# Two-layer transformer trunk with gated mixing, attention and feed-forward blocks

A Trainium2 kernel in raw Bass, and a series of changes to it. Each change is traced through the code, then its result is given.

The kernel streams the projection and feed-forward weights in units of eight ticks: a queue on the sync engine loads quarters into `w_raw`, ScalarE rounds each tick into `w_hi`, VectorE stores the rounding residue in `w_lo`, and TensorE sums three kinds of float32r product per tick from the split weights and split activations. The ring of `w_hi` and `w_lo` has four slots, kept in step by `hi_ready`, `lo_ready` and `pe_ticks`. Work on the results, such as norms, gating, softmax and squared ReLU, is slotted between ticks on ScalarE and VectorE, with GPSIMD raising variances to the power -0.5. In layer 0 a spatial gate multiplies TensorE's mix with `uT` in scratch columns of `tmp` (the view `junk`), and the product is split into `hid_hi` and `hid_lo` for the output projection. Ordering between engines is by explicit semaphores.

## The inputs

The reference program's inputs, by name, type and shape:

~~~text
x: float32 [1, 256, 2048]
norm_pre_mix: float32 [2, 2048]
norm_post_mix: float32 [2, 2048]
norm_pre_ffn: float32 [2, 2048]
norm_post_ffn: float32 [2, 2048]
ab_w_in: float32 [1, 2048, 5120]
sgu_ln_g: float32 [1, 1024]
sgu_ln_b: float32 [1, 1024]
sgu_w: float32 [1, 8, 128, 128]
sgu_b: float32 [1, 8, 128]
ab_w_out: float32 [1, 2048, 2048]
sb_w_in: float32 [1, 2048, 6144]
sb_w_out: float32 [1, 2048, 2048]
ffn_w1: float32 [2, 2048, 8192]
ffn_w2: float32 [2, 8192, 2048]
~~~

## The kernel

This version passes the check below. Parts that the changes do not touch are left out, as marked.

~~~python
from contextlib import ExitStack
import numpy as np
import concourse.bass as bass
from concourse import mybir
F32 = mybir.dt.float32
F32R = mybir.dt.float32r
ALU = mybir.AluOpType
ACT = mybir.ActivationFunctionType
AX = mybir.AxisListType
P = 128
T = 256
TB = T // P
D = 2048
KT = D // P
NC = 512
TICKS = KT // 2
QUARTERS = 4
RING = 4
A_W = D // 2
GROUPS = A_W // P
LAYERS = 2
DFF = 4 * D
FGROUPS = DFF // D
HG = 4
L0_HEADS = 8
L1_GROUPS = 4
SCALE = float(P) ** -0.5
RMS_EPS = 1e-6
LN_EPS = 1e-5
TRI = 3 * P
FAR = 1e30
ROW_HALVES = [(b, slice(h * D // 2, (h + 1) * D // 2)) for b in range(TB) for h in range(2)]
WARM_UP = 8
X_PARTS = 4
U_IN0, U_OUT0, U_FFN0, U_IN1, U_OUT1, U_FFN1, UNITS = 0, 10, 14, 46, 58, 62, 94
OUT_ORDER = ([(u, s) for u in range(3) for s in range(6)] + [(u, s) for u in range(3) for s in (6, 7)]
             + [(3, s) for s in range(8)])
OUT_BUF = [0, 1, 2, 0]
OUT_POST = {20: 0, 22: 1, 24: 2}
# ... lines 40 to 51 left out
def trunk_kernel(nc, x_in, pre_mix, post_mix, pre_ffn, post_ffn, ab_w_in, ln_g, ln_b, sgu_w, sgu_b,
                 ab_w_out, sb_w_in, sb_w_out, ffn_w1, ffn_w2, shapes, out):
    ctx = ExitStack()
    with ctx:
        def sb(name, shape, dt=F32):
            return ctx.enter_context(nc.sbuf_tensor(name, shape, dt))
        def sem(name):
            return ctx.enter_context(nc.semaphore(name))
# ... lines 60 to 63 left out
        hid_hi = sb("hid_hi", [P, KT, T], F32R)
        hid_lo = sb("hid_lo", [P, KT, T], F32R)
        w_raw = sb("w_raw", [P, QUARTERS, 4, NC])
        w_hi = sb("w_hi", [P, RING, 2, NC], F32R)
# ... lines 68 to 70 left out
        gpre = sb("gpre", [P, 4 * KT])
        qT = sb("qT", [P, HG, T])
        kT = sb("kT", [P, HG, T])
        v_sb = sb("v_sb", [P, TB, NC])
        sgu_wT = sb("sgu_wT", [P, GROUPS, P])
        sgu_bb = sb("sgu_bb", [P, GROUPS, P])
        zs = sb("zs", [P, HG, TRI])
        tmp = sb("tmp", [P, HG, TRI])
        ssy = sb("ssy", [P, TB, 4])
        ssx = sb("ssx", [P, TB, 2])
        rst = sb("rst", [P, 10])
        neg_half = sb("neg_half", [P, 2])
        warm = sb("warm", [P, 2])
        rs_bc = sb("rs_bc", [P, T])
        bn = sb("bn", [P, TB, 2, 6])
        bna = sb("bna", [P, TB, 2])
        mx = sb("mx", [P, 2, HG])
        den = sb("den", [P, 2, HG])
        rden = sb("rden", [P, 2, HG])
        ps = ctx.enter_context(nc.psum_tensor("ps", [P, 8, 512], F32))
        ident, suffix, minus_ones = (cst[:, i * P:(i + 1) * P] for i in range(3))
        far_c, count_c, mask_c = (cst[:, 3 * P + i * TRI:3 * P + (i + 1) * TRI] for i in range(3))
        va_n = y_sb[:, 0, :].rearrange("p (b c) -> p b c", b=TB)
        uT = y_sb[:, 1, :].rearrange("p (f t) -> p f t", t=T)
        sgu_nat = v_sb[:, :, :].rearrange("p b (g j) -> p (b g) j", j=P)
        gain_rows = tmp[0:4 * KT, HG - 1, 0:P]
        relu_t, sq_t = qT, kT
        junk = tmp[:, 0:HG, :].rearrange("p h c -> p (h c)")
        junk_x = zs[:, 0:HG, :].rearrange("p h c -> p (h c)")
        rs_rep = junk[:, 0:T].rearrange("p (b j) -> p b j", b=TB)
        rs_tiles = rs_bc[:, :].unsqueeze(1).broadcast_to([P, HG, T])
        lng_b, lnb_b = gpost[:, 0:A_W], gpost[:, A_W:D]
        def bank2(b):
            return ps[:, 2 * b:2 * b + 2, :]
        def bank2_tiles(b):
            return bank2(b).rearrange("p b (f t) -> p (b f) t", t=T)
        s_x = [sem(f"s_x{i}") for i in range(3)]
        s_id = sem("s_id")
        s_cst = sem("s_cst")
        s_ones = sem("s_ones")
        s_row0 = sem("s_row0")
        s_rows = sem("s_rows")
        s_sguw = sem("s_sguw")
        s_sgub = sem("s_sgub")
        raw_landed = [sem(f"raw_landed{i}") for i in range(QUARTERS)]
        s_w0 = sem("s_w0")
        s_gp = sem("s_gp")
        s_out = sem("s_out")
        hi_ready = sem("hi_ready")
        lo_ready = sem("lo_ready")
        pe_ticks = sem("pe_ticks")
        s_block0 = sem("s_block0")
        post_done = sem("post_done")
        act_post = sem("act_post")
        s_tril = sem("s_tril")
        s_half = sem("s_half")
        s_warm = sem("s_warm")
        s_mean = sem("s_mean")
        s_pow = sem("s_pow")
        s_prepT = sem("s_prepT")
        s_prep = sem("s_prep")
        s_ssx = sem("s_ssx")
        s_ssy = sem("s_ssy")
        s_yg = sem("s_yg")
        s_ysum = sem("s_ysum")
        s_yl = sem("s_yl")
        s_xupd = sem("s_xupd")
        s_dve = sem("s_dve")
        s_rep = sem("s_rep")
        s_rt = sem("s_rt")
        s_tr = sem("s_tr")
        s_ehi = sem("s_ehi")
        s_elo = sem("s_elo")
        s_y0 = sem("s_y0")
        f_relu, f_sq, f_hi = sem("f_relu"), sem("f_sq"), sem("f_hi")
        s_ln = sem("s_ln")
        s_mix, s_gate, s_ghi, s_glo = sem("s_mix"), sem("s_gate"), sem("s_ghi"), sem("s_glo")
        s_sgt = sem("s_sgt")
        s_sc = sem("s_sc")
        s_zs = sem("s_zs")
        s_sm = sem("s_sm")
        s_ex = sem("s_ex")
        s_pn = sem("s_pn")
        s_pT = sem("s_pT")
        s_pc = sem("s_pc")
        s_ab = sem("s_ab")
        s_sp = sem("s_sp")
        s_S = sem("s_S")
        s_e = sem("s_e")
        s_a = sem("s_a")
        s_o = sem("s_o")
        s_ohi = sem("s_ohi")
        s_olo = sem("s_olo")
        block = ctx.enter_context(nc.Block())
        @block.sync
        def _(sp):
            def load_quarter(u, q, w, k0, col):
                if not (isinstance(u, int) and u == 0):
                    sp.wait_ge(lo_ready, 8 * u + (2 * q - 6))
                src = w[bass.ds(k0 + 4 * P * q, 4 * P), bass.ds(col, NC)].rearrange("(k p) n -> p k n", p=P)
                sp.dma_start(w_raw[:, q, :, :], src).then_inc(raw_landed[q], 16)
            def load_unit(u, w, k0, col):
                for q in range(QUARTERS):
                    load_quarter(u, q, w, k0, col)
            def load_out(u0, w):
                at = 0
                for u, s in OUT_ORDER:
                    if s % 2 == 0:
                        sp.wait_ge(lo_ready, 8 * u0 + 2 * at - 6)
                        src = w[4 * P * (s // 2):4 * P * (s // 2 + 1), u * NC:(u + 1) * NC]
                        sp.dma_start(w_raw[:, at % 4, :, :], src.rearrange("(k p) n -> p k n", p=P)
                                     ).then_inc(raw_landed[at % 4], 16)
                        at += 1
            def load_gain(gain, layer, free_after):
                sp.wait_ge(post_done, free_after)
                sp.dma_start(gpost[:, :], gain[layer:layer + 1, :].partition_broadcast(P)
                             ).then_inc(s_gp, 16)
            def load_ffn(u0, layer):
                w1, w2 = ffn_w1[layer], ffn_w2[layer]
# ... lines 190 to 200 left out
            def load_x(i, cols):
                sp.dma_start(x_sb[:, :, cols], x_in[0][:, cols].rearrange("(b p) d -> p b d", p=P)
                             ).then_inc(s_x[i], 16)
            def load_first(i, signal):
                src = ab_w_in[0][2 * P * i:2 * P * (i + 1), 2 * NC:3 * NC]
                sp.dma_start(w_raw[:, 0, 2 * i:2 * i + 2, :], src.rearrange("(k p) n -> p k n", p=P)
                             ).then_inc(signal, 16)
# ... lines 208 to 242 left out
        def _(pool):
            nc.gpsimd.memset(rs_bc[:, :], 0.0).then_inc(s_warm, 1)
            nc.gpsimd.memset(neg_half[:, :], -0.5).then_inc(s_half, 1)
            pool.wait_ge(s_half, 1)
            done = 0
            def power(cols):
                nonlocal done
                done += 1
                pool.wait_ge(s_mean, done)
                nc.gpsimd.tensor_tensor(rst[:, cols], rst[:, cols], neg_half[:, 0:cols.stop - cols.start], ALU.pow
                                        ).then_inc(s_pow, 1)
            rs_y0, rs_y1, rs_x, rs_ln = slice(2, 3), slice(3, 4), slice(6, 8), slice(8, 10)
# ... lines 255 to 267 left out
        def _(act):
            def conv(u, t):
                if isinstance(u, int) and 8 * u + t == 0:
                    act.wait_ge(s_w0, 16)
                else:
                    act.wait_ge(raw_landed[t // 2], 16 * (u + 1))
                if not (isinstance(u, int) and 8 * u + t < RING):
                    act.wait_ge(pe_ticks, 8 * u + (t - RING + 1))
                h = 2 * (t % 2)
                nc.scalar.activation(w_hi[:, t % RING, :, :], w_raw[:, t // 2, h:h + 2, :], ACT.Copy
                                     ).then_inc(hi_ready, 1)
            def conv_at(u, t):
                if t < 4:
                    conv(u, t + 4)
                elif not (isinstance(u, int) and u == UNITS - 1):
                    conv(u + 1, t - 4)
            def unit(u, post, extras=None, first=1):
                for t in range(first, TICKS):
                    for f in (extras or {}).get(t, []):
                        f()
                    conv_at(u, t)
                post()
                if not (isinstance(u, int) and u == UNITS - 1):
                    conv(u + 1, 4)
            def unit_finished(u):
                act.wait_ge(pe_ticks, 8 * u + 8)
            def nothing():
                pass
            def evacuate(k, j):
                act.wait_ge(s_tr, 8 * k + j + 1)
                b = 2 + j if j < 6 else j - 4
                for i in range(2):
                    kt = 2 * j + i
                    last = nc.scalar.activation(act_hi[:, kt, :], ps[:, b, i * T:(i + 1) * T], ACT.Copy,
                                                scale=gpre[:, k * KT + kt:k * KT + kt + 1])
                last.then_inc(s_ehi, 1)
            def fill(k, u):
                for j in range(8):
                    if k == 0 or 2 <= j < 5:
                        conv(u, j)
                    evacuate(k, j)
                    if k == 0 and j >= 4:
                        squares_x_half(k, j - 4)
                    elif k and j in (3, 4):
                        squares_x_half(k, j - 1)
            squares = [0, 0]
            def junk_free():
                for semaphore, n in zip((s_ssx, s_ssy), squares):
                    if n:
                        act.wait_ge(semaphore, n)
            def squares_x_half(k, i):
                b, half = ROW_HALVES[i]
                if k:
                    act.wait_ge(s_xupd, 2 * X_PARTS * (k - 1) + 2 * (i + 1))
                else:
                    for semaphore in ((s_x[2],) if i % 2 else s_x[0:2]):
                        act.wait_ge(semaphore, 16)
                junk_free()
                squares[0] += 1
                nc.scalar.activation(junk_x[:, 0:D // 2], x_sb[:, b, half], ACT.Square,
                                     accum_out=ssx[:, b, i % 2:i % 2 + 1]).then_inc(s_ssx, 1)
            def square_y(src, c, b):
                junk_free()
                squares[1] += 1
                nc.scalar.activation(junk[:, 2 * NC:3 * NC], src, ACT.Square, accum_out=ssy[:, b, c:c + 1]
                                     ).then_inc(s_ssy, 1)
            def transition(k, u, source, ready):
                for b in range(TB):
                    ready(b)
                    square_y(source[b], 3, b)
                    if k < 4:
                        if b == 0:
                            conv(u, 0)
                            conv(u, 1)
                        else:
                            squares_x_half(k, 0)
                            squares_x_half(k, 1)
                            fill(k, u)
            def l0_exp(grp):
                act.wait_ge(s_sm, 4 * grp + 4)
                nc.scalar.activation(zs[:, :, :], zs[:, :, :], ACT.Exp).then_inc(s_ex, 1)
            def l0_copy_pT(n):
                act.wait_ge(s_pT, n + 1)
                b = 2 * (n % 2)
                nc.scalar.activation(tmp[:, b:b + 2, :], ps[:, 6:8, 0:TRI], ACT.Copy).then_inc(s_pc, 1)
            def o_hi(n, b, tile):
                act.wait_ge(s_o, n + 1)
                nc.scalar.activation(hid_hi[:, bass.ds(tile, 2), :],
                                     ps[:, 6 + b, :].rearrange("p (h t) -> p h t", t=T), ACT.Copy).then_inc(s_ohi, 1)
            def l0_extras(grp):
                return {9: [lambda: l0_exp(grp)], 13: [lambda: l0_copy_pT(2 * grp)],
                        14: [lambda: l0_copy_pT(2 * grp + 1)],
                        15: [lambda: o_hi(2 * grp, 0, 8 + 4 * grp)],
                        17: [lambda: o_hi(2 * grp + 1, 1, 8 + 4 * grp + 2)]}
# ... lines 362 to 372 left out
            def l1_weights(b, grp):
                z = zs[:, 2 * b:2 * b + 2, :]
                act.wait_ge(s_e, 2 * grp + (b + 1))
                nc.scalar.activation(z, z, ACT.Exp).then_inc(s_a, 1)
            def l1_extras(grp):
                return {4: [lambda: l1_logs(0, grp)], 6: [lambda: l1_logs(1, grp)],
                        9: [lambda: l1_weights(0, grp)], 11: [lambda: o_hi(2 * grp + 4, 0, 4 * grp)],
                        14: [lambda: l1_weights(1, grp)], 15: [lambda: o_hi(2 * grp + 5, 1, 4 * grp + 2)]}
            def qkv_group(u, extras):
                for i in range(3):
                    unit(u + i, nothing, {t - 8 * i: f for t, f in extras.items() if 8 * i < t < 8 * i + 8})
# ... lines 384 to 388 left out
            def out_phase(u0, extras, k):
                for t in range(1, 28):
                    for f in extras.get(t, []):
                        f()
                    if t in OUT_POST:
                        act.wait_ge(pe_ticks, 8 * u0 + t)
                        sum_squares_psum(u0, OUT_POST[t])
                    conv_at(u0 + t // 8, t % 8)
                def ready(b):
                    if b == 0:
                        act.wait_ge(s_block0, k)
                    else:
                        act.wait_ge(pe_ticks, 8 * u0 + 32)
                transition(k, u0 + 4, [ps[:, b, :] for b in range(TB)], ready)
            def ffn(u0, layer):
                f0 = 16 * layer
                def up(g, jj, par):
                    u, f = u0 + 8 * g + 2 * jj + par, f0 + 4 * g + 2 * jj + par
                    def post():
                        act.wait_ge(f_relu, f + 1)
                        act.wait_ge(post_done, u)
                        nc.scalar.activation(sq_t[:, :, :], relu_t[:, :, :], ACT.Square).then_inc(f_sq, 1)
                        act.wait_ge(f_sq, f + 1)
                        nc.scalar.activation(hid_hi[:, bass.ds(8 * jj + 4 * par, 4), :], sq_t[:, :, :], ACT.Copy
                                             ).then_inc(f_hi, 1)
                    unit(u, post)
                def group_up(g):
                    with act.Fori(0, 2) as jj:
                        for par in range(2):
                            up(g, jj, par)
                with act.Fori(0, FGROUPS - 1) as g:
                    group_up(g)
                    with act.Fori(0, 2) as jj:
                        for par in range(2):
                            unit(u0 + 8 * g + 4 + 2 * jj + par, nothing)
                group_up(FGROUPS - 1)
                total = [junk[:, b * NC:(b + 1) * NC] for b in range(TB)]
                u = u0 + 8 * (FGROUPS - 1) + 4
                def ready(b, j=3):
                    act.wait_ge(s_ysum, 8 * layer + 2 * j + b + 1)
                for j in range(3):
                    def post(j=j):
                        for b in range(TB):
                            ready(b, j)
                            square_y(total[b], j, b)
                    unit(u + j, post)
                for t in range(1, 4):
                    conv_at(u + 3, t)
                transition(2 * layer + 2, u + 4, total, ready)
            def load_gain_rows(i, g, l, signal):
                act.dma_start(tmp[i * KT:(i + 1) * KT, HG - 1, 0:P], g[l].rearrange("(k p) -> k p", p=P)
                              ).then_inc(signal, 16)
            load_gain_rows(0, pre_mix, 0, s_row0)
            act.dma_start(ident, shapes[:, 0:P]).then_inc(s_id, 16)
            act.dma_start(cst[:, P:3 * P], shapes[:, P:3 * P]).then_inc(s_ones, 16)
            for i, (g, l) in enumerate(((pre_ffn, 0), (pre_mix, 1), (pre_ffn, 1))):
                load_gain_rows(i + 1, g, l, s_rows)
            act.wait_ge(s_half, 1)
            nc.scalar.activation(warm[:, :], neg_half[:, :], ACT.Copy)
            act.wait_ge(s_prepT, 1)
            nc.scalar.activation(gpre[:, 0:KT], ps[:, 0, 0:KT], ACT.Copy).then_inc(s_prep, 1)
            act.wait_ge(s_prep, 1)
            fill(0, 0)
            def gelu_v(j):
                unit_finished(j)
                act.wait_ge(s_pow, 1)
                for b in range(TB):
                    last = nc.scalar.activation(va_n[:, b, j * NC:(j + 1) * NC], ps[:, 2 * j + b, :], ACT.Gelu,
                                                scale=rst[:, 6 + b:7 + b])
                last.then_inc(act_post, 1)
            def gelu_u(j):
                act.wait_ge(post_done, 3 + j)
                nc.scalar.activation(uT[:, 4 * j:4 * j + 4, :], (qT, kT)[j][:, :, :], ACT.Gelu).then_inc(act_post, 1)
            def gate_hi(m):
                act.wait_ge(s_gate, m + 1)
                nc.scalar.activation(hid_hi[:, 2 * m:2 * m + 2, :],
                                     gated, ACT.Copy
                                     ).then_inc(s_ghi, 1)
            gated = junk[:, 512:1024].rearrange("p (g t) -> p g t", t=T)
            def small_parts():
                act.wait_ge(s_prepT, 2)
                nc.scalar.activation(gpre[:, KT:4 * KT], ps[:, 5, KT:4 * KT], ACT.Copy).then_inc(s_prep, 1)
                act.wait_ge(s_prepT, 4)
                nc.scalar.activation(sgu_wT[:, :, :], ps[:, 6:8, :].rearrange("p b (g i) -> p (b g) i", i=P), ACT.Copy
                                     ).then_inc(s_prep, 1)
            unit(0, lambda: gelu_v(0), first=4)
            unit(1, lambda: gelu_v(1), {6: [small_parts]})
            for j in range(2):
                unit(2 + j, lambda j=j: gelu_u(j))
            qkv_group(4, {m + 1: [lambda m=m: gate_hi(m)] for m in range(4)})
            qkv_group(7, l0_extras(0))
            out_phase(U_OUT0, l0_extras(1), 1)
            ffn(U_FFN0, 0)
            qkv_group(U_IN1, {})
            with act.Fori(1, L1_GROUPS) as g:
                qkv_group(U_IN1 + 3 * g, l1_extras(g - 1))
            out_phase(U_OUT1, l1_extras(L1_GROUPS - 1), 3)
            ffn(U_FFN1, 1)
        @block.vector
        def _(dve):
            steps, powers = [0], [0]
            def chain(ins):
                steps[0] += 1
                ins.then_inc(s_dve, 1)
                dve.wait_ge(s_dve, steps[0])
            def conv(u, t):
                dve.wait_ge(hi_ready, 8 * u + (t + 1))
                h = 2 * (t % 2)
                nc.vector.tensor_tensor(w_lo[:, t % RING, :, :], w_raw[:, t // 2, h:h + 2, :],
                                        w_hi[:, t % RING, :, :].bitcast(F32), ALU.subtract).then_inc(lo_ready, 1)
            def conv_at(u, t):
                if t < 4:
                    conv(u, t + 4)
                elif not (isinstance(u, int) and u == UNITS - 1):
                    conv(u + 1, t - 4)
            def unit(u, post, extras=None, first=1):
                for t in range(first, TICKS):
                    for f in (extras or {}).get(t, []):
                        f()
                    conv_at(u, t)
                post()
                if not (isinstance(u, int) and u == UNITS - 1):
                    conv(u + 1, 4)
            def unit_finished(u):
                dve.wait_ge(pe_ticks, 8 * u + 8)
            def rsqrt(dst, src, scale, eps):
                nc.vector.tensor_scalar(dst, src, scale, eps, ALU.mult, ALU.add).then_inc(s_mean, 1)
                powers[0] += 1
                dve.wait_ge(s_pow, powers[0])
# ... lines 518 to 528 left out
            def evacuate(k, j):
                dve.wait_ge(s_ehi, 8 * k + j + 1)
                b = 2 + j if j < 6 else j - 4
                for i in range(2):
                    kt = 2 * j + i
                    last = nc.vector.scalar_tensor_tensor(
                        act_lo[:, kt, :], ps[:, b, i * T:(i + 1) * T], gpre[:, k * KT + kt:k * KT + kt + 1],
                        act_hi[:, kt, :].bitcast(F32), ALU.mult, ALU.subtract)
                last.then_inc(s_elo, 1)
            def fill(k, u):
                for j in range(8):
                    if k == 0 or 1 <= j < 5:
                        conv(u, j)
                    if k == 0 or j >= 1:
                        evacuate(k, j)
                    if k and j == 5:
                        power = mean_x(k)
                    if k and j == 6:
                        scale_rows(power)
                if k:
                    scale_tiles(k)
            def mean_x(k):
                dve.wait_ge(s_ssx, 4 * (k + 1))
                chain(nc.vector.tensor_reduce(rst[:, 4:6], ssx[:, :, :], AX.X, ALU.add))
                return raise_power(nc.vector.tensor_scalar(rst[:, 6:8], rst[:, 4:6], 1.0 / D, RMS_EPS,
                                                           ALU.mult, ALU.add))
# ... lines 555 to 559 left out
            def scale_tiles(k):
                dve.wait_ge(s_rt, k + 1)
                chain(nc.vector.tensor_copy(rs_bc[:, :], ps[:, 4, 0:T]))
            def transition(k, u, take):
# ... lines 564 to 574 left out
                if k < 4:
                    conv(u, 0)
                take(1, 0)
                power = mean_y(1)
# ... lines 579 to 592 left out
            def halves(t):
                return t[:, :, 0:P], t[:, :, P:TRI]
# ... lines 595 to 614 left out
            def o_lo(n, b, tile):
                dve.wait_ge(s_ohi, n + 1)
                nc.vector.tensor_tensor(hid_lo[:, bass.ds(tile, 2), :], ps[:, 6 + b, :].rearrange("p (h t) -> p h t", t=T),
                                        hid_hi[:, bass.ds(tile, 2), :].bitcast(F32), ALU.subtract).then_inc(s_olo, 1)
            def l0_extras(grp):
                e = {2 + h: [lambda h=h: l0_scores(h, 4 * grp + h)] for h in range(4)}
                e.update({6: [lambda: l0_max(grp)], 7: [lambda: l0_less_max(grp)], 9: [lambda: l0_count(grp)],
                          10: [lambda: l0_normalise(grp)], 15: [lambda: o_lo(2 * grp, 0, 8 + 4 * grp)],
                          17: [lambda: o_lo(2 * grp + 1, 1, 8 + 4 * grp + 2)]})
                return e
            def l1_scores(h, grp):
                dve.wait_ge(s_sc, 4 * grp + (8 + h + 1))
                nc.vector.tensor_tensor(zs[:, h, :], ps[:, 6 + h % 2, 0:TRI], mask_c, ALU.add).then_inc(s_zs, 1)
# ... lines 628 to 635 left out
            def l1_extras(grp):
# ... lines 637 to 641 left out
                return e
            def qkv_group(u, extras):
                def post_q():
                    unit_finished(u)
                    nc.vector.scalar_tensor_tensor(qT[:, :, :], bank2_tiles(0), SCALE, rs_tiles, ALU.mult, ALU.mult
                                                   ).then_inc(post_done, 1)
                def post_k():
                    unit_finished(u + 1)
                    nc.vector.tensor_tensor(kT[:, :, :], bank2_tiles(1), rs_tiles, ALU.mult).then_inc(post_done, 1)
                def post_v():
                    unit_finished(u + 2)
                    for b in range(TB):
                        last = nc.vector.tensor_scalar(v_sb[:, b, :], ps[:, 4 + b, :], rst[:, 6 + b:7 + b], None, ALU.mult)
                    last.then_inc(post_done, 1)
                for i, post in enumerate((post_q, post_k, post_v)):
                    unit(u + i, post, {t - 8 * i: f for t, f in extras.items() if 8 * i < t < 8 * i + 8})
            def out_phase(u0, extras, k):
                def post(c, t):
                    dve.wait_ge(pe_ticks, 8 * u0 + t)
                    dve.wait_ge(s_gp, 16 * k)
                    cols = slice(c * NC, (c + 1) * NC)
                    for b in (1, 0):
                        if b == 0:
                            dve.wait_ge(s_ssy, 8 * (k - 1) + 2 * c + 1)
                        ins = nc.vector.tensor_tensor(y_sb[:, b, cols], ps[:, 2 * OUT_BUF[c] + b, :], gpost[:, cols],
                                                      ALU.mult)
                        ins.then_inc(s_yg, 1)
                    dve.wait_ge(s_ssy, 8 * (k - 1) + 2 * c + 2)
                    dve.wait_ge(s_yg, 6 * (k // 2) + 2 * c + 2)
                    dve.sem_inc(post_done, 1)
                for t in range(1, 28):
                    for f in extras.get(t, []):
                        f()
                    if t in OUT_POST:
                        post(OUT_POST[t], t)
                    conv_at(u0 + t // 8, t % 8)
                def take(b, step):
                    if step:
                        cols = slice(3 * NC, 4 * NC)
                        nc.vector.tensor_tensor(y_sb[:, b, cols], ps[:, b, :], gpost[:, cols], ALU.mult
                                                ).then_inc(s_yl, 1)
                        dve.wait_ge(s_yl, 2 * k - 1 + b)
                transition(k, u0 + 4, take)
            def ffn(u0, layer):
                f0 = 16 * layer
                def up(g, jj, par):
                    u, f = u0 + 8 * g + 2 * jj + par, f0 + 4 * g + 2 * jj + par
                    def post():
# ... lines 690 to 693 left out
                        tiles = bass.ds(8 * jj + 4 * par, 4)
                        nc.vector.tensor_tensor(hid_lo[:, tiles, :], sq_t[:, :, :], hid_hi[:, tiles, :].bitcast(F32),
                                                ALU.subtract).then_inc(post_done, 1)
                    unit(u, post)
# ... lines 698 to 715 left out
                k = 2 * layer + 2
                total = [junk[:, b * NC:(b + 1) * NC] for b in range(TB)]
                def complete(j, b):
                    if j:
# ... lines 720 to 744 left out
                            unit_finished(u3 + 3)
                        complete(3, b)
                    else:
                        gained(3, b).then_inc(s_yl, 1)
                        dve.wait_ge(s_yl, 2 * k - 1 + b)
                transition(k, u3 + 4, take)
            dve.wait_ge(s_ones, 16)
            fill(0, 0)
            def stats_v(j):
                dve.wait_ge(act_post, j + 1)
                for b in range(TB):
                    last = nc.vector.bn_stats(bn[:, b, j, :], va_n[:, b, j * NC:(j + 1) * NC])
                last.then_inc(post_done, 1)
            def layernorm_v(step):
                if step == 0:
                    dve.wait_ge(post_done, 2)
                    for b in range(TB):
                        chain(nc.vector.bn_aggr(bna[:, b, :], bn[:, b, :, :]))
                    rsqrt(rst[:, 8:10], bna[:, :, 1], 1.0, LN_EPS)
                    for b in range(TB):
                        nc.vector.tensor_scalar(va_n[:, b, :], va_n[:, b, :], bna[:, b, 0:1], rst[:, 8 + b:9 + b],
                                                ALU.subtract, ALU.mult).then_inc(s_ln, 1)
                else:
                    dve.wait_ge(s_ln, step + 1)
                    dve.wait_ge(s_sgub, 48)
                    g = (lng_b if step == 1 else lnb_b).unsqueeze(1).broadcast_to([P, TB, A_W])
                    nc.vector.tensor_tensor(va_n, va_n, g, ALU.mult if step == 1 else ALU.add).then_inc(s_ln, 1)
            def post_u(j):
                unit_finished(2 + j)
                nc.vector.tensor_tensor((qT, kT)[j][:, :, :], bank2_tiles(j), rs_tiles, ALU.mult).then_inc(post_done, 1)
            mixed = junk[:, 0:512].rearrange("p (g c i) -> p g c i", g=2, i=P)
            gated = junk[:, 512:1024].rearrange("p (g t) -> p g t", t=T)
            def gate(m):
                dve.wait_ge(s_mix, m + 1)
                dve.wait_ge(act_post, 4)
                bias = sgu_bb[:, 2 * m:2 * m + 2, :].unsqueeze(2).broadcast_to([P, 2, TB, P])
                nc.vector.tensor_tensor(mixed, ps[:, 6 + m % 2, :].rearrange("p (g c i) -> p g c i", g=2, i=P), bias,
                                        ALU.add).then_inc(s_sgt, 1)
                dve.wait_ge(s_sgt, m + 1)
                nc.vector.tensor_tensor(gated, junk[:, 0:512].rearrange("p (g t) -> p g t", t=T),
                                        uT[:, 2 * m:2 * m + 2, :], ALU.mult).then_inc(s_gate, 1)
            def gate_lo(m):
                dve.wait_ge(s_ghi, m + 1)
                nc.vector.tensor_tensor(hid_lo[:, 2 * m:2 * m + 2, :], gated,
                                        hid_hi[:, 2 * m:2 * m + 2, :].bitcast(F32), ALU.subtract).then_inc(s_glo, 1)
            power_x = mean_x(0)
            unit(0, lambda: stats_v(0), first=4)
            unit(1, lambda: stats_v(1), {1: [lambda: scale_rows(power_x)], 3: [lambda: scale_tiles(0)]})
            unit(2, lambda: post_u(0), {1 + i: [lambda i=i: layernorm_v(i)] for i in range(3)})
            unit(3, lambda: post_u(1))
            gates = {1: [lambda: gate(0)], 5: [lambda: gate_lo(3)]}
            for m in range(1, 4):
                gates[1 + m] = [lambda m=m: gate_lo(m - 1), lambda m=m: gate(m)]
            qkv_group(4, gates)
            qkv_group(7, l0_extras(0))
            out_phase(U_OUT0, l0_extras(1), 1)
            ffn(U_FFN0, 0)
            qkv_group(U_IN1, {})
            with dve.Fori(1, L1_GROUPS) as g:
                qkv_group(U_IN1 + 3 * g, l1_extras(g - 1))
            out_phase(U_OUT1, l1_extras(L1_GROUPS - 1), 3)
            ffn(U_FFN1, 1)
        @block.tensor
        def _(pe):
            def mm(dst, lhsT, rhs, start, stop):
                return nc.tensor.matmul(dst, lhsT, rhs, start=start, stop=stop, skip_group_check=True)
            def tick_tokens(buf, s, slot, hi, lo, ready):
                pe.wait_ge(lo_ready, ready)
                for i in range(2):
                    kt = 2 * s + i
                    for b in range(TB):
                        dst, tok = ps[:, 2 * buf + b, :], slice(b * P, (b + 1) * P)
                        mm(dst, hi[:, kt, tok], w_hi[:, slot, i, :], kt == 0, False)
                        mm(dst, hi[:, kt, tok], w_lo[:, slot, i, :], False, False)
                        last = mm(dst, lo[:, kt, tok], w_hi[:, slot, i, :], False, kt == KT - 1)
                last.then_inc(pe_ticks, 1)
            def tick_features(buf, s, slot, hi, lo, ready):
                pe.wait_ge(lo_ready, ready)
                for i in range(2):
                    kt = 2 * s + i
                    for f in range(4):
                        dst, cols = ps[:, 2 * buf + f // 2, (f % 2) * T:(f % 2 + 1) * T], slice(f * P, (f + 1) * P)
                        mm(dst, w_hi[:, slot, i, cols], hi[:, kt, :], kt == 0 and f % 2 == 0, False)
                        mm(dst, w_hi[:, slot, i, cols], lo[:, kt, :], False, False)
                        last = mm(dst, w_lo[:, slot, i, cols], hi[:, kt, :], False, kt == KT - 1)
                last.then_inc(pe_ticks, 1)
            def closing_ticks(buf, u):
                for b in range(TB):
                    for s in range(4, TICKS):
                        if b == 0:
                            pe.wait_ge(lo_ready, 8 * u + s + 1)
                        for i in range(2):
# ... lines 837 to 839 left out
                            mm(dst, hid_hi[:, kt, tok], w_lo[:, slot, i, :], False, False)
                            last = mm(dst, hid_lo[:, kt, tok], w_hi[:, slot, i, :], False, kt == KT - 1)
                        if b == 1:
                            last.then_inc(pe_ticks, 1)
                    if b == 0:
                        last.then_inc(s_block0, 1)
            def unit(u, tick, buf, hi=act_hi, lo=act_lo, fresh=None, extras=None, before=None, closing=False):
                need = u if fresh is not None else u - 1
                if not (isinstance(need, int) and need <= 0):
                    pe.wait_ge(post_done, need)
                for s in range(TICKS):
                    for f in (extras or {}).get(s, []):
                        f()
                    if fresh is not None:
                        late_transposes(fresh, s)
                        pe.wait_ge(s_elo, 8 * fresh + s + 1)
                    if closing and s == 4:
                        closing_ticks(buf, u)
                        break
                    if before is not None:
                        before(s)
                    tick(buf, s, s % RING, hi, lo, 8 * u + (s + 1))
# ... lines 862 to 869 left out
                def updated(b, j):
                    pe.wait_ge(s_xupd, 2 * X_PARTS * (k - 1) + X_PARTS * b + j // 2 + 1)
# ... lines 872 to 883 left out
            def late_transposes(k, s):
# ... lines 885 to 892 left out
                for j in pairs:
                    if j >= 6:
                        pe.wait_ge(s_elo, 8 * k + j - 5)
                    if k == 0 or j >= 6:
                        transpose_pair(j, 0)
                    transpose_pair(j, 1).then_inc(s_tr, 1)
                if k and s == 4:
                    transpose_scales(k)
            def transpose_scales(k):
# ... lines 902 to 929 left out
            def l0_values(n, b):
                pe.wait_ge(s_pc, n - n % 2 + 2)
                values(b, tmp[:, 2 * b:2 * b + 2, :])
            def l0_extras(grp):
                e = {2 + h: [lambda h=h: l0_scores(h, 4 * grp + h)] for h in range(4)}
                e.update({13: [lambda: l0_pT(2 * grp)], 14: [lambda: l0_pT(2 * grp + 1)],
                          15: [lambda: l0_values(2 * grp, 0)], 16: [lambda: l0_values(2 * grp + 1, 1)]})
                return e
# ... lines 938 to 957 left out
            def l1_values(b, grp):
                pe.wait_ge(s_a, 2 * grp + (b + 1))
                values(b, zs[:, 2 * b:2 * b + 2, :])
            def l1_extras(grp):
# ... lines 962 to 964 left out
                return e
            def qkv_group(u, extras, fresh=None):
                for i, tick in enumerate((tick_features, tick_features, tick_tokens)):
                    unit(u + i, tick, i, fresh=fresh if i == 0 else None,
                         extras={t - 8 * i: f for t, f in extras.items() if 8 * i <= t < 8 * i + 8})
            def out_phase(u0, extras, ready):
                for t, (u, s) in enumerate(OUT_ORDER):
                    for f in extras.get(t, []):
                        f()
                    if s == 0:
                        pe.wait_ge(post_done, u0 + (1 if u == 3 else 0 if u == 2 else -1))
                    if t < 6 or t in (18, 19):
                        for semaphore, value in ready(s):
                            pe.wait_ge(semaphore, value)
                    if t == 28:
                        closing_ticks(OUT_BUF[u], u0 + 3)
                        break
                    tick_tokens(OUT_BUF[u], s, t % RING, hid_hi, hid_lo, 8 * u0 + t + 1)
            def ffn(u0, k):
                def up(g):
                    with pe.Fori(0, 2) as jj:
                        for par in range(2):
                            unit(u0 + 8 * g + 2 * jj + par, tick_features, par)
                def down_pairs(g):
                    with pe.Fori(0, 2) as jj:
                        for par in range(2):
                            down_unit(g, jj, par)
                def down_unit(g, jj, par, closing=False):
                    def hidden_ready(s):
                        if s % 2 == 0:
                            pe.wait_ge(post_done, u0 + 8 * g + (s // 2 + 1))
                    unit(u0 + 8 * g + 4 + 2 * jj + par, tick_tokens, par, hid_hi, hid_lo,
                         before=hidden_ready, closing=closing)
                unit(u0, tick_features, 0, fresh=k)
                for j in range(1, 4):
                    unit(u0 + j, tick_features, j % 2)
                down_pairs(0)
                with pe.Fori(1, FGROUPS - 1) as g:
                    up(g)
                    down_pairs(g)
                up(FGROUPS - 1)
                for j in range(4):
                    down_unit(FGROUPS - 1, j // 2, j % 2, closing=j == 3)
# ... lines 1008 to 1013 left out
            def small_parts():
                pe.wait_ge(s_rows, 48)
                nc.tensor.transpose(ps[:, 5, 0:4 * KT], gain_rows, ident[0:4 * KT, 0:4 * KT]).then_inc(s_prepT, 1)
                pe.wait_ge(s_tril, 1)
                for g in range(GROUPS):
                    last = nc.tensor.transpose(ps[:, 6 + g // 4, (g % 4) * P:(g % 4 + 1) * P], sgu_nat[:, g, :], ident)
                    if g % 4 == 3:
                        last.then_inc(s_prepT, 1)
# ... lines 1022 to 1037 left out
            unit(3, tick_features, 1)
            qkv_group(4, {1 + m: [lambda m=m: mix(m)] for m in range(4)})
            qkv_group(7, l0_extras(0))
            def ready0(s):
                if s < 4:
                    return [(s_glo, s + 1)]
                return [(s_olo, s - 3)]
# ... lines 1045 to 1047 left out
            transposes(2, U_IN1)
            qkv_group(U_IN1, {}, fresh=2)
            with pe.Fori(1, L1_GROUPS) as g:
                qkv_group(U_IN1 + 3 * g, l1_extras(g - 1))
            out_phase(U_OUT1, l1_extras(L1_GROUPS - 1), lambda s: [(s_olo, 4 + s + 1)])
            transposes(3, U_FFN1)
            ffn(U_FFN1, 3)
_INS = ['x', 'norm_pre_mix', 'norm_post_mix', 'norm_pre_ffn', 'norm_post_ffn', 'ab_w_in', 'sgu_ln_g', 'sgu_ln_b',
        'sgu_w', 'sgu_b', 'ab_w_out', 'sb_w_in', 'sb_w_out', 'ffn_w1', 'ffn_w2']
_OUT = ((1, T, D), 'float32')
def kernel(**inputs):
# ... lines 1059 to 1067 left out
    for name, a in arrays.items():
        args.append(nc.dram_tensor(name, a.shape, _mybir.dt.from_np(a.dtype), kind="ExternalInput").ap())
    args.append(nc.dram_tensor("out_dram", _OUT[0], _mybir.dt.from_np(_np.dtype(_OUT[1])), kind="ExternalOutput").ap())
# ... lines 1071 to 1074 left out
~~~

## The check

Each version is built for the chip and then run in the instruction-level simulator with its race detector on. The run must end, and the outputs must be finite and agree with the reference within bounds. A version can fail by a data race (a PSUM bank conflict among them), a semaphore race, a deadlock, NaN or inf, wrong values, a read of memory that it has not written, or a refusal by the build. The simulator fills memory that was never written with NaN and refuses most reads of bytes that still belong to an earlier tile.

## Change 1, to the kernel above

~~~diff
--- before.py
+++ after.py
@@ -99,6 +99,7 @@
         junk_x = zs[:, 0:HG, :].rearrange("p h c -> p (h c)")
         rs_rep = junk[:, 0:T].rearrange("p (b j) -> p b j", b=TB)
         rs_tiles = rs_bc[:, :].unsqueeze(1).broadcast_to([P, HG, T])
+        gated = [junk[:, i * 512:(i + 1) * 512].rearrange("p (g t) -> p g t", t=T) for i in (1, 2)]
         lng_b, lnb_b = gpost[:, 0:A_W], gpost[:, A_W:D]
         def bank2(b):
             return ps[:, 2 * b:2 * b + 2, :]
@@ -303,7 +304,7 @@
                 last.then_inc(s_ehi, 1)
             def fill(k, u):
                 for j in range(8):
-                    if k == 0 or 2 <= j < 5:
+                    if 2 <= j < 5 or k == 0 and j > 0:
                         conv(u, j)
                     evacuate(k, j)
                     if k == 0 and j >= 4:
@@ -441,10 +442,11 @@
             load_gain_rows(0, pre_mix, 0, s_row0)
             act.dma_start(ident, shapes[:, 0:P]).then_inc(s_id, 16)
             act.dma_start(cst[:, P:3 * P], shapes[:, P:3 * P]).then_inc(s_ones, 16)
+            act.wait_ge(s_half, 1)
+            nc.scalar.activation(warm[:, :], neg_half[:, :], ACT.Gelu)
             for i, (g, l) in enumerate(((pre_ffn, 0), (pre_mix, 1), (pre_ffn, 1))):
                 load_gain_rows(i + 1, g, l, s_rows)
-            act.wait_ge(s_half, 1)
-            nc.scalar.activation(warm[:, :], neg_half[:, :], ACT.Copy)
+            conv(0, 0)
             act.wait_ge(s_prepT, 1)
             nc.scalar.activation(gpre[:, 0:KT], ps[:, 0, 0:KT], ACT.Copy).then_inc(s_prep, 1)
             act.wait_ge(s_prep, 1)
@@ -773,19 +775,20 @@
                 unit_finished(2 + j)
                 nc.vector.tensor_tensor((qT, kT)[j][:, :, :], bank2_tiles(j), rs_tiles, ALU.mult).then_inc(post_done, 1)
             mixed = junk[:, 0:512].rearrange("p (g c i) -> p g c i", g=2, i=P)
-            gated = junk[:, 512:1024].rearrange("p (g t) -> p g t", t=T)
             def gate(m):
                 dve.wait_ge(s_mix, m + 1)
                 dve.wait_ge(act_post, 4)
+                if m:
+                    dve.wait_ge(s_gate, m)
                 bias = sgu_bb[:, 2 * m:2 * m + 2, :].unsqueeze(2).broadcast_to([P, 2, TB, P])
                 nc.vector.tensor_tensor(mixed, ps[:, 6 + m % 2, :].rearrange("p (g c i) -> p g c i", g=2, i=P), bias,
                                         ALU.add).then_inc(s_sgt, 1)
                 dve.wait_ge(s_sgt, m + 1)
-                nc.vector.tensor_tensor(gated, junk[:, 0:512].rearrange("p (g t) -> p g t", t=T),
+                nc.vector.tensor_tensor(gated[m % 2], junk[:, 0:512].rearrange("p (g t) -> p g t", t=T),
                                         uT[:, 2 * m:2 * m + 2, :], ALU.mult).then_inc(s_gate, 1)
             def gate_lo(m):
                 dve.wait_ge(s_ghi, m + 1)
-                nc.vector.tensor_tensor(hid_lo[:, 2 * m:2 * m + 2, :], gated,
+                nc.vector.tensor_tensor(hid_lo[:, 2 * m:2 * m + 2, :], gated[m % 2],
                                         hid_hi[:, 2 * m:2 * m + 2, :].bitcast(F32), ALU.subtract).then_inc(s_glo, 1)
             power_x = mean_x(0)
             unit(0, lambda: stats_v(0), first=4)
@@ -794,7 +797,7 @@
             unit(3, lambda: post_u(1))
             gates = {1: [lambda: gate(0)], 5: [lambda: gate_lo(3)]}
             for m in range(1, 4):
-                gates[1 + m] = [lambda m=m: gate_lo(m - 1), lambda m=m: gate(m)]
+                gates[1 + m] = [lambda m=m: gate(m), lambda m=m: gate_lo(m - 1)]
             qkv_group(4, gates)
             qkv_group(7, l0_extras(0))
             out_phase(U_OUT0, l0_extras(1), 1)
~~~

The change gives `gate` two alternating `gated` buffers in `junk`, issues `gate(m)` before `gate_lo(m - 1)`, warms ScalarE with Gelu and moves `conv(0, 0)` ahead of `fill`. Two things are to be checked: whether `hid_hi` and `hid_lo` sum to the product of `gate(m)` given the `junk` columns `gate_hi` reads, and whether each such read is ordered before a later `gate` overwrites those columns.

The ScalarE block keeps its local `gated = junk[:, 512:1024].rearrange("p (g t) -> p g t", t=T)`, so `gate_hi(m)` reads columns 512 to 1023 for every `m`. `gate(1)` and `gate(3)` write columns 1024 to 1535, so `hid_hi` tiles 2, 3, 6 and 7 hold the preceding gate's rounded product. `gate_lo(m)` waits for `s_ghi` of m + 1 and subtracts that same `hid_hi` from `gated[m % 2]`, so the sum is still the product of `gate(m)`. The matmuls omit only `lo` times `w_lo`, a rounding residue: precision falls, the value stays.

Columns 512 to 1023 are rewritten by `gate(2)` at VectorE tick 3. `gate_lo(0)` at tick 2 waits for `s_ghi` of 1, covering `gate_hi(0)`. `gate_hi(1)` precedes ScalarE's `conv(4, 6)`, and VectorE's `conv(4, 6)` at tick 2 waits for `hi_ready` of 39. The Trainium skill (PSUM page) calls ScalarE's queue strict FIFO, so that count covers `gate_hi(1)`.

`conv(0, 0)` runs once, since ScalarE's `fill(0, 0)` starts converting at j = 1, and `dve.wait_ge(s_gate, m)` protects `mixed`.

Verdict: it passes the check.

Result: the version passed the check.

## Change 2, on top of change 1

~~~diff
--- before.py
+++ after.py
@@ -304,7 +304,7 @@
                 last.then_inc(s_ehi, 1)
             def fill(k, u):
                 for j in range(8):
-                    if 2 <= j < 5 or k == 0 and j > 0:
+                    if k == 0 or 2 <= j < 5:
                         conv(u, j)
                     evacuate(k, j)
                     if k == 0 and j >= 4:
@@ -442,11 +442,10 @@
             load_gain_rows(0, pre_mix, 0, s_row0)
             act.dma_start(ident, shapes[:, 0:P]).then_inc(s_id, 16)
             act.dma_start(cst[:, P:3 * P], shapes[:, P:3 * P]).then_inc(s_ones, 16)
-            act.wait_ge(s_half, 1)
-            nc.scalar.activation(warm[:, :], neg_half[:, :], ACT.Gelu)
             for i, (g, l) in enumerate(((pre_ffn, 0), (pre_mix, 1), (pre_ffn, 1))):
                 load_gain_rows(i + 1, g, l, s_rows)
-            conv(0, 0)
+            act.wait_ge(s_half, 1)
+            nc.scalar.activation(warm[:, :], neg_half[:, :], ACT.Copy)
             act.wait_ge(s_prepT, 1)
             nc.scalar.activation(gpre[:, 0:KT], ps[:, 0, 0:KT], ACT.Copy).then_inc(s_prep, 1)
             act.wait_ge(s_prep, 1)
@@ -464,9 +463,7 @@
             def gate_hi(m):
                 act.wait_ge(s_gate, m + 1)
                 nc.scalar.activation(hid_hi[:, 2 * m:2 * m + 2, :],
-                                     gated, ACT.Copy
-                                     ).then_inc(s_ghi, 1)
-            gated = junk[:, 512:1024].rearrange("p (g t) -> p g t", t=T)
+                                     gated[m % 2], ACT.Copy).then_inc(s_ghi, 1)
             def small_parts():
                 act.wait_ge(s_prepT, 2)
                 nc.scalar.activation(gpre[:, KT:4 * KT], ps[:, 5, KT:4 * KT], ACT.Copy).then_inc(s_prep, 1)
@@ -477,7 +474,7 @@
             unit(1, lambda: gelu_v(1), {6: [small_parts]})
             for j in range(2):
                 unit(2 + j, lambda j=j: gelu_u(j))
-            qkv_group(4, {m + 1: [lambda m=m: gate_hi(m)] for m in range(4)})
+            qkv_group(4, {m + 2: [lambda m=m: gate_hi(m)] for m in range(4)})
             qkv_group(7, l0_extras(0))
             out_phase(U_OUT0, l0_extras(1), 1)
             ffn(U_FFN0, 0)
~~~

The change makes `gate_hi` read `gated[m % 2]` one tick later, and returns `conv(0, 0)` to `fill` and the warm-up to its Copy form and earlier place. Two things are to be checked: whether `gate_hi(m)` and `gate_lo(m)` have read `gated[m % 2]` before `gate(m + 2)` overwrites it, and whether the waits on `s_gate`, `s_ghi` and `hi_ready` can all be met with `gate_hi` at tick `m + 2`.

`gate_hi(m)`, `gate(m)` and `gate_lo(m)` now all index the shared list. `gate(2)` rewrites `gated[0]` at VectorE tick 3. One tick earlier `gate_lo(0)` waits for `s_ghi` of 1, which `gate_hi(0)` raises after its read. The multiply of `gate(2)` waits for `s_sgt` of 3, raised by an add queued behind `gate_lo(0)` in VectorE's strict FIFO queue, so both readers are done. For `gated[1]`, `gate_lo(1)` at tick 3 waits for `s_ghi` of 2, and `gate(3)` follows at tick 4 behind `s_sgt` of 4.

`gate_hi(m)` at ScalarE tick m + 2 needs `s_gate` of m + 1, raised at VectorE tick m + 1. The `conv` calls ahead of it at ticks 1 to 4 need `pe_ticks` of 34 to 37, hence `lo_ready` of 34 to 37, which `conv(4, 1)` to `conv(4, 4)` raise before unit 4 begins. `gate_lo(m)` then finds `s_ghi` of m + 1, so no wait closes a circle. `fill` calls `conv(0, 0)` to `conv(0, 7)`: eight increments of `hi_ready` for VectorE's waits of 1 to 8.

Verdict: it passes the check.

Result: the version passed the check.

## Change 3, on top of change 1

~~~diff
--- before.py
+++ after.py
@@ -464,9 +464,7 @@
             def gate_hi(m):
                 act.wait_ge(s_gate, m + 1)
                 nc.scalar.activation(hid_hi[:, 2 * m:2 * m + 2, :],
-                                     gated, ACT.Copy
-                                     ).then_inc(s_ghi, 1)
-            gated = junk[:, 512:1024].rearrange("p (g t) -> p g t", t=T)
+                                     gated[m % 2], ACT.Copy).then_inc(s_ghi, 1)
             def small_parts():
                 act.wait_ge(s_prepT, 2)
                 nc.scalar.activation(gpre[:, KT:4 * KT], ps[:, 5, KT:4 * KT], ACT.Copy).then_inc(s_prep, 1)
~~~

The change removes the local `gated` of the ScalarE block and lets `gate_hi` read the shared `gated[m % 2]`. Two things are to be checked: whether `gate_hi(m)` reads the buffer that `gate(m)` filled and `gate_lo(m)` subtracts from, and whether both readers of `gated[m % 2]` have finished before `gate(m + 2)` writes it again.

With the local line gone, `gated` inside `gate_hi` is the list built beside `rs_tiles`, and `gated[m % 2]` is the index that `gate(m)` writes and `gate_lo(m)` reads. `gate_hi(m)` waits for `s_gate` of m + 1, raised by the multiply of `gate(m)`, and `gate_lo(m)` waits for `s_ghi` of m + 1. `hid_hi` therefore holds the rounded product and `hid_lo` its remainder, for four gates of two tiles each.

`gate(2)` writes `gated[0]` at VectorE tick 3. `gate_lo(0)` stands at tick 2 behind `s_ghi` of 1, so `gate_hi(0)` has read. The multiply waits for `s_sgt` of 3, whose add is queued after `gate_lo(0)`; the Trainium skill (PSUM page) states that VectorE's queue is strict FIFO, so that count covers the read. `gate(3)` at tick 4 writes `gated[1]` after `gate_lo(1)` has waited for `s_ghi` of 2 at tick 3, and its multiply waits for `s_sgt` of 4.

The one `mixed` buffer is held by `dve.wait_ge(s_gate, m)`: its add starts after the preceding multiply has ended. `gate(m)` itself waits for no `s_ghi`, and the `gate_lo(m - 2)` ahead of it needs `gate_hi(m - 2)`, which ScalarE runs before `gate_hi(m)`, so `gate_hi(m)` is released.

Verdict: it passes the check.

Result: the version passed the check.

## Change 4, on top of change 3

~~~diff
--- before.py
+++ after.py
@@ -475,7 +475,7 @@
             unit(1, lambda: gelu_v(1), {6: [small_parts]})
             for j in range(2):
                 unit(2 + j, lambda j=j: gelu_u(j))
-            qkv_group(4, {m + 1: [lambda m=m: gate_hi(m)] for m in range(4)})
+            qkv_group(4, {m + 2: [lambda m=m: gate_hi(m)] for m in range(4)})
             qkv_group(7, l0_extras(0))
             out_phase(U_OUT0, l0_extras(1), 1)
             ffn(U_FFN0, 0)
@@ -776,8 +776,6 @@
             def gate(m):
                 dve.wait_ge(s_mix, m + 1)
                 dve.wait_ge(act_post, 4)
-                if m:
-                    dve.wait_ge(s_gate, m)
                 bias = sgu_bb[:, 2 * m:2 * m + 2, :].unsqueeze(2).broadcast_to([P, 2, TB, P])
                 nc.vector.tensor_tensor(mixed, ps[:, 6 + m % 2, :].rearrange("p (g c i) -> p g c i", g=2, i=P), bias,
                                         ALU.add).then_inc(s_sgt, 1)
~~~

The change moves `gate_hi(m)` to tick `m + 2` and removes the wait on `s_gate` at the head of `gate(m)`. Two things are to be checked: whether the multiply of `gate(m - 1)` has finished reading `mixed` before the add of `gate(m)` writes it, and whether `gate_hi(m)` and `gate_lo(m)` have read `gated[m % 2]` before `gate(m + 2)` overwrites it.

`mixed` is the single view `junk[:, 0:512]`. The multiply of `gate(0)` reads it and then raises `s_gate` to 1; the add of `gate(1)` writes it. VectorE runs that multiply at tick 1, then `conv(4, 5)`, then the add at tick 2. Ahead of the add stand `s_mix` of 2, which TensorE raises for the bank to be read, `act_post` of 4, raised in unit 3, and the wait of `conv(4, 5)` for `hi_ready` of 38. ScalarE raises that 38 at tick 1, but `gate_hi(0)`, with its wait for `s_gate` of 1, now stands behind it at tick 2. The wait for `s_sgt` of 1 covers only the add of `gate(0)`. No semaphore orders the multiply's read before the new write.

`gated` itself is safe: `gate_lo(0)` waits for `s_ghi` of 1 at tick 2, before `gate(2)`, and `gate_lo(1)` for 2 before `gate(3)`.

The Trainium skill (VectorE page) finds one intervening VectorE instruction, as `conv(4, 5)` is here, enough to remove a stale read after a write, but it measured no write after a read, so what a chip would do is not settled. The race detector demands a semaphore for `mixed`, and none is left.

Verdict: it fails with a data race.

Result: the version failed with a data race.

~~~text
RaceCondition: Single-core race (core 0)
WRITE(tmp) without proper synchronization with prior op READ(tmp) which is DVE instruction #73, but this WRITE is only synchronized with DVE instructions through #72.
Prior Instruction I-3061 : DVE TensorTensor wait:S[s_sgt]>=1 out=[dt.float32@tmp_set+512:[[1536, 128], [1, 512]]] in=[dt.float32@tmp_set:[[1536, 128], [1, 512]], dt.float32@y_sb_set+2048:[[4096, 128], [1, 512]]] op=AluOpType.mult  update:S[s_gate]++1
Current Instruction I-3066 : DVE TensorTensor wait:S[act_post]>=4 out=[dt.float32@tmp_set:[[1536, 128], [1, 512]]] in=[dt.float32@ps_set+3584:[[4096, 128], [1, 512]], dt.float32@sgu_bb_set+256:[[1024, 128], [128, 2], [0, 2], [1, 128]]] op=AluOpType.add  update:S[s_sgt]++1
~~~

## Change 5, to the kernel above

~~~diff
--- before.py
+++ after.py
@@ -441,10 +441,11 @@
             load_gain_rows(0, pre_mix, 0, s_row0)
             act.dma_start(ident, shapes[:, 0:P]).then_inc(s_id, 16)
             act.dma_start(cst[:, P:3 * P], shapes[:, P:3 * P]).then_inc(s_ones, 16)
+            act.wait_ge(s_half, 1)
+            nc.scalar.activation(warm[:, :], neg_half[:, :], ACT.Gelu)
             for i, (g, l) in enumerate(((pre_ffn, 0), (pre_mix, 1), (pre_ffn, 1))):
                 load_gain_rows(i + 1, g, l, s_rows)
-            act.wait_ge(s_half, 1)
-            nc.scalar.activation(warm[:, :], neg_half[:, :], ACT.Copy)
+            conv(0, 0)
             act.wait_ge(s_prepT, 1)
             nc.scalar.activation(gpre[:, 0:KT], ps[:, 0, 0:KT], ACT.Copy).then_inc(s_prep, 1)
             act.wait_ge(s_prep, 1)
~~~

The change warms ScalarE with Gelu before the remaining gain-row loads and calls `conv(0, 0)` ahead of the first `gpre` copy, leaving `fill` as it was. Two things are to be checked: whether `hi_ready` rises exactly once per tick so that the VectorE `conv` waits match their slots, and whether every write of `w_hi` slot 0 is ordered against the VectorE and TensorE reads of it.

ScalarE now calls `conv(0, 0)` before the first `gpre` copy, and `fill(0, 0)`, with `if k == 0 or 2 <= j < 5:`, calls it again at j = 0. Each call ends in `.then_inc(hi_ready, 1)`, so `hi_ready` reaches 2 with only slot 0 written. VectorE's `conv(0, 1)` waits for 2 and may thus read slot 1 before ScalarE's `conv(0, 1)` fills it: every count runs one ahead of its slot.

A fault at slot 0 is met sooner. The first call raises `hi_ready` to 1, which releases VectorE's `conv(0, 0)`, a read of `w_hi[:, 0, :, :]`. The second call writes that slot. Its own wait is `s_w0` of 16, already met, and `pe_ticks` is skipped because `8 * u + t < RING`. Between the two calls ScalarE waits for `s_prepT` and `s_prep`, which concern the gain rows, and never for `lo_ready`, the signal that VectorE's read has ended.

The count of 2 that exposes slot 1 is raised by this second write, so the unordered write of `w_hi` over VectorE's read comes first.

Verdict: it fails with a data race.

Result: the version failed with a data race.

~~~text
RaceCondition: Single-core race (core 0)
WRITE(w_hi) without proper synchronization with prior op READ(w_hi) which is DVE instruction #1, but this WRITE is only synchronized with DVE instructions through #0.
Prior Instruction I-2927 : DVE TensorTensor wait:S[hi_ready]>=1 out=[dt.float32r@w_lo_set:[[4096, 128], [1, 1024]]] in=[dt.float32@w_raw_set:[[8192, 128], [1, 1024]], dt.float32@w_hi_set:[[4096, 128], [1, 1024]]] op=AluOpType.subtract  update:S[lo_ready]++1
Current Instruction I-879 : ACT Activation wait:S[s_w0]>=16 out=[dt.float32r@w_hi_set:[[4096, 128], [1, 1024]]] in=[dt.float32@w_raw_set:[[8192, 128], [1, 1024]], 0, 1, 0] func=ActivationFunctionType.Copy  update:S[hi_ready]++1
~~~

## Change 6, on top of change 2

~~~diff
--- before.py
+++ after.py
@@ -304,7 +304,7 @@
                 last.then_inc(s_ehi, 1)
             def fill(k, u):
                 for j in range(8):
-                    if k == 0 or 2 <= j < 5:
+                    if 2 <= j < 5 or k == 0 and j > 0:
                         conv(u, j)
                     evacuate(k, j)
                     if k == 0 and j >= 4:
~~~

The change alters the condition in the ScalarE `fill` so that, for `k == 0`, `conv(u, j)` is called only for `j > 0`. Two things are to be checked: whether `w_hi` slot 0 holds the converted first tick before VectorE and TensorE read it, and whether `hi_ready` reaches each count that the VectorE `conv` waits for, with the matching slot written.

In the version it starts from, the only ScalarE call of `conv(0, 0)` is the one in `fill(0, 0)` at j = 0; the lines before `fill` hold the warm-up copy and the `gpre` copy and no `conv`. The new condition `2 <= j < 5 or k == 0 and j > 0` is false for j = 0, so nothing converts tick 0. ScalarE's first conversion is `conv(0, 1)`, which writes slot 1. The next writer of slot 0 is `conv(0, 4)`, and that waits for `pe_ticks` of 1, a tick TensorE runs only after `lo_ready` reaches 1.

VectorE's `fill(0, 0)` still calls `conv(0, 0)`, with a wait for `hi_ready` of 1. The increment of ScalarE's `conv(0, 1)` meets it, and VectorE reads `w_hi[:, 0, :, :]`, which no instruction has written.

The counts are a second fault: each is reached one conversion late, and 94 units of 8 ticks get 751 increments against a last wait for 752. The read of slot 0 is VectorE's very first conversion, so it is met before any wait runs short, and TensorE is still held by `lo_ready`.

Verdict: it reads memory that it has not written, or goes out of bounds.

Result: the version read memory that it had not written, or went out of bounds.

~~~text
RuntimeError: Attempt to read data for sbuf tensor w_hi (id: 13) accessed memory that's uninitialized
~~~

## Change 7, on top of change 1

~~~diff
--- before.py
+++ after.py
@@ -477,7 +477,7 @@
             unit(1, lambda: gelu_v(1), {6: [small_parts]})
             for j in range(2):
                 unit(2 + j, lambda j=j: gelu_u(j))
-            qkv_group(4, {m + 1: [lambda m=m: gate_hi(m)] for m in range(4)})
+            qkv_group(4, {m + 2: [lambda m=m: gate_hi(m)] for m in range(4)})
             qkv_group(7, l0_extras(0))
             out_phase(U_OUT0, l0_extras(1), 1)
             ffn(U_FFN0, 0)
~~~

The change moves `gate_hi(m)` on ScalarE from tick `m + 1` to tick `m + 2`, with its local `gated` view kept. Two things are to be checked: whether each `gate_hi` read of `junk[:, 512:1024]` is ordered against the writes of `gate(0)` and `gate(2)` to those columns, and whether `hid_hi` and `hid_lo` together represent the product of `gate(m)` for every `m`.

The ScalarE block's local `gated` is `junk[:, 512:1024]`, so all four `gate_hi` calls read those columns. `gate(0)` writes them at VectorE tick 1, and `gate_hi(0)` waits for `s_gate` of 1. `gate(2)` writes them again at tick 3. Before that, `gate_lo(0)` at tick 2 has waited for `s_ghi` of 1, which covers `gate_hi(0)` only. `gate_hi(1)` now stands at ScalarE tick 3, behind `conv(4, 6)`. VectorE's wait for `hi_ready` of 39 at tick 2 is met by that conversion and says nothing of `gate_hi(1)`. The wait for `s_ghi` of 2 belongs to `gate_lo(1)`, which follows `gate(2)`. So `gate_hi(1)`, released by `s_gate` of 2, may be reading while the multiply of `gate(2)` writes.

The values do not decide it. `gate_lo(m)` subtracts from `gated[m % 2]` whatever `hid_hi` holds, so the pair still sums to the product of `gate(m)`, up to rounding.

The race detector judges the accesses: the read by `gate_hi(1)` and the write by `gate(2)` have no semaphore between them.

Verdict: it fails with a data race.

Result: the version failed with a data race.

~~~text
RaceCondition: Single-core race (core 0)
WRITE(tmp) without proper synchronization with prior op READ(tmp) which is Activation instruction #77, but this WRITE is only synchronized with Activation instructions through #76.
Prior Instruction I-1045 : ACT Activation wait:S[s_gate]>=2 out=[dt.float32r@hid_hi_set+512:[[4096, 128], [1, 512]]] in=[dt.float32@tmp_set+512:[[1536, 128], [1, 512]], 0, 1, 0] func=ActivationFunctionType.Copy  update:S[s_ghi]++1
Current Instruction I-3079 : DVE TensorTensor wait:S[s_sgt]>=3 out=[dt.float32@tmp_set+512:[[1536, 128], [1, 512]]] in=[dt.float32@tmp_set:[[1536, 128], [1, 512]], dt.float32@y_sb_set+3072:[[4096, 128], [1, 512]]] op=AluOpType.mult  update:S[s_gate]++1
~~~
